# A change to a kernel

A Trainium2 kernel in Tile. Each change is traced through the code before it is run; then its result is given, and at the end why.

## The inputs

From the reference program:

~~~python
D_MODEL = 1024
BATCH = 1
SEQ = 2048
DEPTH = 1
GRID_W = 64
CTX_LEN = 256
ATT_HEADS = D_MODEL // 256
ATT_QK_DIM = 64
ATT_V_DIM = 2 * ATT_QK_DIM
ATT_WIDTH = ATT_HEADS * ATT_V_DIM
ATT_QK_WIDTH = ATT_HEADS * 2 * ATT_QK_DIM
LRU_WIDTH = D_MODEL - ATT_WIDTH
LRU_BLOCKS = 8
LRU_BLOCK_DIM = LRU_WIDTH // LRU_BLOCKS
LRU_C = 8.0
CONV_W = 4
CONV_LEFT = CONV_W // 2
IN_WIDTH = 2 * ATT_QK_WIDTH + ATT_WIDTH + 2 * LRU_WIDTH
FFN_HIDDEN = int(math.ceil(8 * D_MODEL / 3 / 256)) * 256
N_MOD = 6
Q_BLOCK = 128
ROPE_BASE = 10000.0
ROPE_FREQS = ATT_QK_DIM // 4
ATT_SCALE = ATT_QK_DIM ** -0.5
DEEPNORM_ALPHA = (2 * DEPTH) ** 0.25
DEEPNORM_BETA = (8 * DEPTH) ** -0.25
LN_EPS = 1e-6
RMS_EPS = 1e-5
kernel_name = 'hybrid_diffattn_rglru_block'
_first_inputs = setup_inputs
_narrow_inputs = setup_inputs
~~~

The reference program's inputs, by name, type and shape:

~~~text
x: float32 [1, 2048, 1024]
c: float32 [1, 1024]
ctx: float32 [1, 256, 1024]
c_ctx: float32 [1024]
w_ada: float32 [1, 1024, 6144]
b_ada: float32 [1, 6144]
w_in: float32 [1, 1024, 2560]
lam_q: float32 [1, 2, 64]
lam_k: float32 [1, 2, 64]
subln_g: float32 [1, 128]
conv_w: float32 [1, 4, 512]
conv_b: float32 [1, 512]
lru_w_gates: float32 [1, 2, 2, 8, 64, 64]
lru_b_gates: float32 [1, 2, 2, 8, 64]
lru_lambda: float32 [1, 2, 512]
w_out: float32 [1, 1024, 1024]
ln1_g: float32 [1, 1024]
ln1_b: float32 [1, 1024]
w_ffn_in: float32 [1, 1024, 5632]
w_ffn_out: float32 [1, 2816, 1024]
ln2_g: float32 [1, 1024]
ln2_b: float32 [1, 1024]
~~~

## The kernel

This version passes the check below. Parts that the changes do not touch are left out, as marked.

~~~python
import math
from contextlib import ExitStack
import numpy as np
import concourse.bass as bass
import concourse.tile as tile
from concourse import mybir
from concourse.masks import make_identity
from concourse._compat import with_exitstack
F32 = mybir.dt.float32
F32R = mybir.dt.float32r
AF = mybir.ActivationFunctionType
ALU = mybir.AluOpType
AX = mybir.AxisListType
PSUM = bass.MemoryType.PSUM
DRAM = bass.MemoryType.DRAM
P = 128
D = 1024
T = 2048
TC = 256
TA = T + TC
KD = D // P
NH = 4
NB = T // 512
NKT = TA // P
FH = 2816
NJ = FH // P
ALPHA = 2.0 ** 0.25
LN_EPS = 1e-6
RMS_EPS = 1e-5
# ... lines 30 to 32 left out
C_C = 0
# ... lines 34 to 39 left out
N_PRM = C_SUB + 1
@with_exitstack
def kernel_body(ctx: ExitStack, tc: tile.TileContext, x, cx, prm_d, w_ada, b_ada, w_in, lqk,
                      w_g, w_out, ln_d, w1, w2, cos_d, sin_d, out, dbg=None):
    nc = tc.nc
    V, S, G, PE = nc.vector, nc.scalar, nc.gpsimd, nc.tensor
    def as32(a):
        return a.bitcast(F32) if a.dtype == F32R else a
    def dma(o, i):
        nc.sync.dma_start(out=as32(o), in_=as32(i))
    dram = ctx.enter_context(tc.tile_pool(name="dram", bufs=1, space=DRAM))
    u_d = [dram.tile([P, TA], F32, tag=f"u{c}", name=f"u_d{c}") for c in range(4)]
    g_d = [dram.tile([P, T], F32, tag=f"g{c}", name=f"g_d{c}") for c in range(4)]
    hs_d = [dram.tile([P, T], F32, tag=f"hs{c}", name=f"hs_d{c}") for c in range(4)]
# ... lines 54 to 62 stand in the diff
    cp = ctx.enter_context(tc.tile_pool(name="cp", bufs=1))
    sm = ctx.enter_context(tc.tile_pool(name="sm", bufs=4))
    prm = cp.tile([P, N_PRM], F32, tag="prm", name="prm")
    dma(prm, prm_d)
    lqkb = cp.tile([P, 2, 2, 64], F32, tag="lqkb", name="lqkb")
    dma(lqkb, lqk.partition_broadcast(P))
    ident = cp.tile([P, P], F32, tag="ident", name="ident")
    make_identity(nc, ident)
    ones = cp.tile([P, 2], F32, tag="ones", name="ones")
# ... lines 72 to 81 stand in the diff
        t = sm.tile([P, n], F32, tag=f"{tag}t", name="rs_t")
        if wide:
            V.tensor_scalar(a, v, FMAX * 2.0 ** -64, 2.0 ** 64, ALU.min, ALU.mult)
            V.tensor_scalar(a, a, 1.0 / P, eps, ALU.mult, ALU.add)
            S.activation(y, a, AF.Sqrt, scale=2.0 ** -20)
            V.reciprocal(y, y)
            V.tensor_scalar(y, y, 2.0 ** -10, None, ALU.mult)
        else:
            V.tensor_scalar(a, v, eps, None, ALU.add)
            S.activation(y, a, AF.Sqrt)
            V.reciprocal(y, y)
        V.tensor_mul(t, a, y)
        V.tensor_mul(t, t, y)
        V.tensor_scalar(t, t, -0.5, 1.5, ALU.mult, ALU.add)
        V.tensor_mul(y, y, t)
        if wide:
            V.tensor_scalar(t, v, FMAX * 2.0 ** -64, None, ALU.is_le)
            V.tensor_mul(y, y, t)
        return y
    def ln_stats(src, mv, i):
        st = sm.tile([P, 2, 6], F32, tag="st", name="st")
        for g in range(2):
            V.bn_stats(st[:, g, :], src[:, g * 512:(g + 1) * 512])
        V.bn_aggr(mv[:, :, i], st)
    def mm3(ps, lh, ll, rh, rl, start, stop):
        PE.matmul(ps, lhsT=lh, rhs=rh, start=start, stop=False)
        PE.matmul(ps, lhsT=lh, rhs=rl, start=False, stop=False)
        PE.matmul(ps, lhsT=ll, rhs=rh, start=False, stop=stop)
    blocks = {"c": (T, TC), 0: (0, 512), 1: (512, 512), 2: (1024, 512), 3: (1536, 512)}
# ... lines 111 to 125 stand in the diff
                    dma(wa, w_ada[t * P:(t + 1) * P, 0:2 * D])
                    for n in range(4):
                        PE.matmul(pm[n][:2], lhsT=sc[:, t, :], rhs=wa[:, n * 512:(n + 1) * 512],
                                  start=(t == 0), stop=(t == KD - 1))
                mrow = ap_.tile([2, 2 * D], F32, tag="mrow", name="mrow", bufs=1)
                pt = psum("aux", "pmt")
                for n in range(4):
                    (V.tensor_copy if n % 2 else S.copy)(mrow[:, n * 512:(n + 1) * 512], pm[n][:2])
                    for i in range(4 * n, 4 * n + 4):
                        PE.transpose(pt[:, 2 * i:2 * i + 2], mrow[:, i * P:(i + 1) * P], ident[:2, :2])
# ... lines 136 to 181 stand in the diff
                ht = hts[b]
# ... lines 183 to 214 stand in the diff
                    xt = norm(order[n + 1])
# ... lines 216 to 232 stand in the diff
            e = cp.tile([P, 8], F32, tag="spe", name="spe")
            acc = cp.tile([P, 8], F32, tag="spacc", name="spacc")
            s_ = cp.tile([P, 8], F32, tag="sps", name="sps")
            V.tensor_scalar(nl, lam, -1.0, None, ALU.mult)
            V.tensor_tensor(e, lam, nl, ALU.max)
            S.activation(e, e, AF.Exp, scale=-1.0)
# ... lines 239 to 253 left out
            def lru(c):
                big = lambda nm: lp.tile([P, TA], F32, tag="big", name=nm, bufs=6)
                ub = lp.tile([P, T + TC + 5], F32, tag="big", name="ub", bufs=6)
# ... lines 257 to 261 left out
                gr = lp.tile([P, 4, P], F32, tag="ul", name="gr", bufs=1)
# ... lines 263 to 286 left out
                    uh = lp.tile([P, 512], F32R, tag="uh", name="uh", bufs=1)
                    ul = lp.tile([P, 512], F32R, tag="ul", name="ul", bufs=1)
# ... lines 289 to 296 left out
                HW = TA // 2
# ... lines 298 to 301 left out
                        ab = lp.tile([P, 2, HW], F32, tag="big", name="ab", bufs=6)
# ... lines 303 to 332 left out
            def lru_out(c):
                hs = lp.tile([P, T], F32, tag="big", name="hs", bufs=6)
                gg = lp.tile([P, T], F32, tag="big", name="gg", bufs=6)
                dma(hs, hs_d[c])
                dma(gg, g_d[c])
                S.activation(gg, gg, AF.Gelu_apprx_tanh)
                yield
                V.tensor_tensor(hs, hs, gg, ALU.mult)
                yield
                yh = lp.tile([P, T], F32R, tag="big", name="yh", bufs=6)
                yl = lp.tile([P, T], F32R, tag="big", name="yl", bufs=6)
# ... lines 344 to 379 stand in the diff
            bg = chain()
            state = {"hold": False, "g_done": False, "end": False}
            def pump(n):
                for _ in range(n):
                    if state["end"] or (state["hold"] and not state["g_done"]):
                        return
                    try:
                        if next(bg) == "drained":
                            state["hold"] = True
# ... lines 389 to 425 stand in the diff
                S.copy(hi, kf)
                G.tensor_tensor(lo, kf, hi.bitcast(F32), ALU.subtract)
                dst = k_d[c] if kind == "k" else q_d[c]
# ... lines 429 to 452 stand in the diff
    V.tensor_tensor(lamp, lqkb[:, 0], lqkb[:, 1], ALU.mult)
    V.tensor_reduce(lamb, lamp, AX.X, ALU.add)
    S.activation(lamb, lamb, AF.Exp)
    nlam = cp.tile([P, 1], F32, tag="nlam", name="nlam")
    sig = cp.tile([P, 1], F32, tag="sig", name="sig")
    V.tensor_tensor(nlam, lamb[:, 0:1], lamb[:, 1:2], ALU.subtract)
    V.tensor_scalar(nlam, nlam, LAM_INIT, -1.0, ALU.add, ALU.mult)
    V.tensor_scalar(nlam, nlam, 1.0e30, -1.0e30, ALU.min, ALU.max)
    V.tensor_scalar(sig, nlam, -1.0, None, ALU.mult)
    V.tensor_tensor(sig, sig, nlam, ALU.max)
# ... lines 463 to 470 stand in the diff
        def load_k(h, m):
            t = kp.tile([P, TA], F32R, tag="k", name="k", bufs=3)
            for part in range(2):
                dma(t[64 * part:64 * part + 64], k_d[h][part, 64 * m:64 * m + 64, :])
# ... lines 475 to 480 left out
        def load_q(h, b):
            t = kp.tile([P, 2, 2, 512], F32R, tag="q", name="q", bufs=2)
            for part in range(2):
                src = q_d[h][part, :, b * 512:(b + 1) * 512].rearrange("(m p) t -> p m t", p=64)
                for r in range(2):
                    dma(t[64 * r:64 * r + 64, :, part, :], src)
            qst[h, b] = t
        ath = {}
        def s_slots(h, b):
            if b == 0:
                load_k(h, 0)
# ... lines 492 to 498 stand in the diff
                es = []
                for m in range(2):
                    et = ep.tile([P, TA], F32, tag=f"e{m}", name=f"e{m}", bufs=3)
                    es.append(et)
                    for cc in range(3):
                        ps = psS.tile([P, 2, 512], F32, tag="s", name="ps_s")
                        for part in range(2):
                            for j in range(2):
                                c0 = (2 * cc + j) * 384
                                PE.matmul(ps[:, j, :384], lhsT=q[:, m, part, qt * P:(qt + 1) * P],
                                          rhs=kst[h, m][:, c0:c0 + 384], start=(part == 0), stop=(part == 1))
# ... lines 510 to 512 left out
                        if cc == 2:
                            V.tensor_reduce(nm[:, m:m + 1], mp[:, 3 * m:3 * m + 3], AX.X, ALU.min)
# ... lines 515 to 521 stand in the diff
                G.tensor_scalar(es[1], es[1], rr, 1.0, ALU.mult, ALU.mult)
                for g in range(3):
                    a = ep.tile([P, 768], F32, tag="a", name="a", bufs=16)
                    G.tensor_tensor(a, es[0][:, g * 768:(g + 1) * 768], es[1][:, g * 768:(g + 1) * 768], ALU.add)
                    ath[h, b, qt, g] = a
        def av_steps(h, b):
# ... lines 528 to 531 left out
            pend = None
            def av(j, ah, al):
                v = vst[h, j // 6]
                vh, vl = v[:, 0, j % 6], v[:, 1, j % 6]
# ... lines 536 to 538 left out
            for j in range(NKT):
# ... lines 540 to 549 left out
                pend = (j, ah, al)
                yield
            av(*pend)
            oh = ep.tile([P, 512], F32R, tag="oh", name="oh", bufs=2)
            ol = ep.tile([P, 512], F32R, tag="ol", name="ol", bufs=2)
            sq = ep.tile([P, 512], F32, tag="sq", name="sq", bufs=1)
# ... lines 556 to 568 stand in the diff
        avq = []
        def av_pump(n):
            while n > 0 and avq:
                try:
                    next(avq[0])
# ... lines 574 to 577 left out
        for n, (h, b) in enumerate(hb):
            if n + 1 < len(hb):
                load_q(*hb[n + 1])
            for s, _ in enumerate(s_slots(h, b)):
                if s == LAG and n > 0:
                    avq.append(av_steps(*hb[n - 1]))
                if avq:
                    credit += 19.0 / 24.0
                    while credit >= 1.0:
                        av_pump(1)
# ... lines 588 to 670 stand in the diff
            ln_stats(xt, mv, 0)
            rs = rsqrt(mv[:, 1], 1, LN_EPS, "l1")
# ... lines 673 to 684 stand in the diff
                ps = psX.tile([P, 512], F32, tag="x", name="ps_x")
                for i in range(4):
                    PE.transpose(ps[:, i * P:(i + 1) * P], xs[i][:, k * P:(k + 1) * P], ident)
                hf = tp.tile([P, 512], F32, tag="hf", name="hf4", bufs=2)
                S.activation(hf, ps, AF.Identity, bias=mod2[:, k:k + 1], scale=mod2[:, 8 + k:9 + k])
                hh = tp.tile([P, 512], F32R, tag="hh", name="hh", bufs=2)
                hl = tp.tile([P, 512], F32R, tag="hl", name="hl", bufs=2)
                S.copy(hh, hf)
# ... lines 693 to 826 stand in the diff
                src = t.bitcast(F32) if t.dtype == F32R else t
                dma(ap[i], src)
def _layout(i):
    f = lambda n: np.asarray(i[n])
    cc = np.stack([f("c")[0], f("c_ctx")]).reshape(2, KD, P).transpose(2, 1, 0).reshape(P, 16)
# ... lines 832 to 837 left out
    prm = np.concatenate([cc, bada, cw, cb, bg, lam, sub], axis=1)
    t = np.arange(T)
    row, col = (t // 64).astype(np.float32), (t % 64).astype(np.float32)
# ... lines 841 to 857 left out
def kernel(**inputs):
# ... lines 859 to 862 left out
    for name, a in _layout(inputs).items():
        a = np.ascontiguousarray(a)
        arrays[f"in_{name}"] = a
        args.append(nc.dram_tensor(f"in_{name}", a.shape, mybir.dt.from_np(a.dtype), kind="ExternalInput").ap())
# ... lines 867 to 871 left out
~~~

## The check

Each version is built for the chip and then run in the instruction-level simulator with its race detector on. The run must end, and the outputs must be finite and agree with the reference within bounds. A version can fail by a data race, a semaphore race, a deadlock, NaN or inf, wrong values, a read of memory that it has not written, or a refusal by the build. The simulator fills memory that was never written with NaN and refuses most reads of bytes that still belong to an earlier tile. Tile gives a tile its slot at its first write; tiles of one tag take their slots in the order in which the code first writes them, while other ready work may be reordered; a deadlock over slots is found when the kernel is built.

## Change 1, to the kernel above

~~~diff
--- before.py
+++ after.py
@@ -54,9 +54,8 @@
     k_d = [dram.tile([2, P, TA], F32R, tag=f"k{h}", name=f"k_d{h}") for h in range(NH)]
     q_d = [dram.tile([2, P, T], F32R, tag=f"q{h}", name=f"q_d{h}") for h in range(NH)]
     v_d = [dram.tile([2, P, NKT, P], F32R, tag=f"v{h}", name=f"v_d{h}") for h in range(NH)]
-    o_d = [dram.tile([2, P, T], F32R, tag=f"o{h}", name=f"o_d{h}") for h in range(NH)]
-    y_d = [dram.tile([2, P, T], F32R, tag=f"y{c}", name=f"y_d{c}") for c in range(4)]
-    ht_d = [dram.tile([P, 2, KD, 512], F32R, tag=f"ht{b}", name=f"ht_d{b}") for b in range(2)]
+    oy_d = [dram.tile([P, 2, 8, 512], F32R, tag=f"oy{b}", name=f"oy_d{b}") for b in range(NB)]
+    ht_d = [dram.tile([P, 2, KD, 512], F32R, tag=f"ht{b}", name=f"ht_d{b}") for b in range(3)]
     h2_d = [dram.tile([P, 2, KD, 512], F32R, tag=f"h2{b}", name=f"h2_d{b}") for b in range(NB)]
     x1_d = [dram.tile([P, D], F32, tag=f"x1{i}", name=f"x1_d{i}") for i in range(16)]
     mod_d = dram.tile([4, D], F32, tag="mod", name="mod_d")
@@ -72,10 +71,11 @@
     V.memset(ones, 1.0)
     neg1 = cp.tile([P, 1], F32, tag="neg1", name="neg1")
     V.memset(neg1, -1.0)
+    silc = cp.tile([P, KD], F32, tag="silc", name="silc")
     mod1 = cp.tile([P, 16, 2], F32, tag="mod1", name="mod1")
     mod2 = cp.tile([P, 16], F32, tag="mod2", name="mod2")
-    s0all = cp.tile([P, NH, 16], F32, tag="s0all", name="s0all")
-    ssall = cp.tile([P, NH, 16], F32, tag="ssall", name="ssall")
+    s0b = [cp.tile([P, NH, 4], F32, tag=f"s0b{b}", name=f"s0b{b}") for b in range(NB)]
+    ssb = [cp.tile([P, NH, 4], F32, tag=f"ssb{b}", name=f"ssb{b}") for b in range(NB)]
     def rsqrt(v, n, eps, tag, wide=False):
         a = sm.tile([P, n], F32, tag=f"{tag}a", name="rs_a")
         y = sm.tile([P, n], F32, tag=f"{tag}y", name="rs_y")
@@ -111,15 +111,30 @@
     with ExitStack() as s12:
         pp = s12.enter_context(tc.tile_pool(name="pp", bufs=4, space=PSUM))
         hp = s12.enter_context(tc.tile_pool(name="hp", bufs=2))
+        wp = s12.enter_context(tc.tile_pool(name="wp", bufs=4))
+        rp = s12.enter_context(tc.tile_pool(name="rp", bufs=2))
         def psum(tag, name):
             return pp.tile([P, 512], F32, tag=tag, name=name)
+        def new_ht():
+            return hp.tile([P, 2, KD, 512], F32R, tag="ht", name="ht")
+        def raw_w(c):
+            raw = wp.tile([P, KD, P], F32, tag="wraw", name="wraw", bufs=2)
+            dma(raw, w_in[c])
+            return raw
+        def prep_w(c):
+            raw = raw_w(c)
+            w = wp.tile([P, 2, KD, P], F32R, tag="w", name="w")
+            S.copy(w[:, 0], raw)
+            V.tensor_tensor(w[:, 1], raw, w[:, 0].bitcast(F32), ALU.subtract)
+            return w
         hts = {}
         with ExitStack() as s1:
-            xp = s1.enter_context(tc.tile_pool(name="xp", bufs=4))
+            xp = s1.enter_context(tc.tile_pool(name="xp", bufs=5))
             with ExitStack() as s0:
                 ap_ = s0.enter_context(tc.tile_pool(name="ada", bufs=3))
                 sc = ap_.tile([P, KD, 2], F32, tag="sc", name="sc", bufs=1)
                 S.activation(sc.rearrange("p a b -> p (a b)"), prm[:, C_C:C_C + 16], AF.Silu)
+                V.tensor_copy(silc, sc[:, :, 0])
                 pm = [psum("proj", f"pm{n}") for n in range(4)]
                 for t in range(KD):
                     wa = ap_.tile([P, 2 * D], F32, tag="wa", name="wa")
@@ -136,46 +151,60 @@
                 V.tensor_tensor(mod1, pt[:, :32].rearrange("p (a b) -> p a b", b=2),
                                 prm[:, C_BADA:C_BADA + 16].unsqueeze(2).to_broadcast([P, 16, 2]), ALU.add)
                 V.tensor_scalar(mod1[:, 8:16, :], mod1[:, 8:16, :], 1.0, None, ALU.add)
-            wp = s1.enter_context(tc.tile_pool(name="wp", bufs=1))
-            wu = wp.tile([P, 2, 4, KD, P], F32R, tag="wu", name="wu")
-            wv = wp.tile([P, 2, 4, KD, P], F32R, tag="wv", name="wv")
-            def load_w1(dst, i, c):
-                raw = xp.tile([P, KD, P], F32, tag="wraw", name="wraw", bufs=2)
-                dma(raw, w_in[c])
-                S.copy(dst[:, 0, i], raw)
-                G.tensor_tensor(dst[:, 1, i], raw, dst[:, 0, i].bitcast(F32), ALU.subtract)
+            vp = s1.enter_context(tc.tile_pool(name="vp", bufs=1))
+            wv = vp.tile([P, 2, 4, KD, P], F32R, tag="wv", name="wv")
+            def ada_rest():
+                for n in range(8):
+                    acc = vp.tile([P, 512], F32, tag="acc", name="adacc")
+                    for t2 in range(4):
+                        wa = vp.tile([P, 2, 512], F32, tag="wa", name="adaw", bufs=2)
+                        dma(wa, w_ada[t2 * 256:(t2 + 1) * 256, 2 * D + n * 512:2 * D + (n + 1) * 512]
+                            .rearrange("(t p) n -> p t n", p=P))
+                        for i in range(2):
+                            t = 2 * t2 + i
+                            if t == 0:
+                                V.tensor_scalar(acc, wa[:, 0], silc[:, 0:1], None, ALU.mult)
+                            else:
+                                V.scalar_tensor_tensor(acc, wa[:, i], silc[:, t:t + 1], acc, ALU.mult, ALU.add)
+                        yield
+                    ps = psum("aux", "ps_ada")
+                    PE.matmul(ps[:1], lhsT=ones[:, 0:1], rhs=acc, start=True, stop=True)
+                    row = vp.tile([1, 512], F32, tag="row", name="row")
+                    S.copy(row, ps[:1])
+                    dma(mod_d[n // 2:n // 2 + 1, (n % 2) * 512:(n % 2 + 1) * 512], row)
+                    yield
+            ada = ada_rest()
+            def ada_pump(n):
+                for _ in range(n):
+                    next(ada, None)
             def norm(b):
                 src = cx if b == "c" else x[blocks[b][0]:blocks[b][0] + 512]
                 n = blocks[b][1] // P
-                mv = xp.tile([P, 2, n], F32, tag="mv", name="mv", bufs=2)
+                mv = sm.tile([P, 2, 4], F32, tag="mv", name="mv", bufs=2)
                 xt = []
                 for i in range(n):
-                    t = xp.tile([P, D], F32, tag="x", name="x", bufs=5)
+                    t = xp.tile([P, D], F32, tag="x", name="x")
                     dma(t, src[i * P:(i + 1) * P])
                     ln_stats(t, mv, i)
                     xt.append(t)
-                rs = rsqrt(mv[:, 1], n, LN_EPS, "ln")
+                rs = rsqrt(mv[:, 1, :n], n, LN_EPS, "ln")
                 for i in range(n):
                     V.tensor_scalar(xt[i], xt[i], mv[:, 0, i:i + 1], rs[:, i:i + 1], ALU.subtract, ALU.mult)
                 return xt
             def lift(b, xt):
                 W = blocks[b][1]
                 w = 1 if b == "c" else 0
-                if b == "c":
-                    ht = hp.tile([P, 2, KD, TC], F32R, tag="htc", name="htc", bufs=1)
-                else:
-                    ht = hp.tile([P, 2, KD, 512], F32R, tag="ht", name="ht")
-                hts[b] = ht
+                ht = hts[b] = new_ht()
                 for k in range(KD):
                     ps = psum("aux", "ps_t")
                     for i, t in enumerate(xt):
                         PE.transpose(ps[:, i * P:(i + 1) * P], t[:, k * P:(k + 1) * P], ident)
-                    hf = xp.tile([P, W], F32, tag="hf", name="hf", bufs=2)
+                    hf = rp.tile([P, W], F32, tag="sh", name="hf")
                     S.activation(hf, ps[:, :W], AF.Identity, bias=mod1[:, k, w:w + 1],
                                  scale=mod1[:, 8 + k, w:w + 1])
-                    V.tensor_copy(ht[:, 0, k, :], hf)
-                    V.tensor_tensor(ht[:, 1, k, :], hf, ht[:, 0, k, :].bitcast(F32), ALU.subtract)
-                if b in (0, 1):
+                    V.tensor_copy(ht[:, 0, k, :W], hf)
+                    V.tensor_tensor(ht[:, 1, k, :W], hf, ht[:, 0, k, :W].bitcast(F32), ALU.subtract)
+                if b in (0, 1, 2):
                     dma(ht_d[b], ht)
             def proj_u(b):
                 t0, W = blocks[b]
@@ -183,32 +212,33 @@
                 for c in range(4):
                     ps = psum("proj", "ps_u")
                     for k in range(KD):
-                        mm3(ps[:, :W], wu[:, 0, c, k], wu[:, 1, c, k], ht[:, 0, k], ht[:, 1, k], k == 0, k == KD - 1)
-                    uo = xp.tile([P, W], F32, tag="uo", name="uo", bufs=2)
+                        mm3(ps[:, :W], wu[c][:, 0, k], wu[c][:, 1, k], ht[:, 0, k, :W], ht[:, 1, k, :W],
+                            k == 0, k == KD - 1)
+                    uo = rp.tile([P, W], F32, tag="kf", name="uo")
                     S.copy(uo, ps[:, :W])
                     dma(u_d[c][:, t0:t0 + W], uo)
+                    ada_pump(1)
             def proj_v(b):
                 t0, W = blocks[b]
                 ht = hts[b]
-                for i2 in range(W // 256):
-                    vh = xp.tile([P, 2, 512], F32R, tag="vh", name="vh", bufs=2)
-                    vl = xp.tile([P, 2, 512], F32R, tag="vl", name="vl", bufs=2)
-                    for i in range(2):
-                        ps = psum("proj", "ps_v")
-                        sl = slice((2 * i2 + i) * P, (2 * i2 + i + 1) * P)
-                        for k in range(KD):
-                            mm3(ps, ht[:, 0, k, sl], ht[:, 1, k, sl], wv[:, 0, :, k], wv[:, 1, :, k],
-                                k == 0, k == KD - 1)
-                        S.copy(vh[:, i], ps)
-                        V.tensor_tensor(vl[:, i], ps, vh[:, i].bitcast(F32), ALU.subtract)
-                    kt = t0 // P + 2 * i2
+                for i in range(W // P):
+                    vh = rp.tile([P, 512], F32R, tag="hi", name="vh")
+                    vl = rp.tile([P, 512], F32R, tag="lo", name="vl")
+                    ps = psum("proj", "ps_v")
+                    sl = slice(i * P, (i + 1) * P)
+                    for k in range(KD):
+                        mm3(ps, ht[:, 0, k, sl], ht[:, 1, k, sl], wv[:, 0, :, k], wv[:, 1, :, k],
+                            k == 0, k == KD - 1)
+                    S.copy(vh, ps)
+                    V.tensor_tensor(vl, ps, vh.bitcast(F32), ALU.subtract)
+                    kt = t0 // P + i
                     for h in range(NH):
-                        dma(v_d[h][0, :, kt:kt + 2, :], vh[:, :, h * P:(h + 1) * P])
-                        dma(v_d[h][1, :, kt:kt + 2, :], vl[:, :, h * P:(h + 1) * P])
-            order = [0, 1, "c", 2, 3]
+                        dma(v_d[h][0, :, kt, :], vh[:, h * P:(h + 1) * P])
+                        dma(v_d[h][1, :, kt, :], vl[:, h * P:(h + 1) * P])
+                    ada_pump(2)
+            order = [0, 1, 2, "c", 3]
             xt = norm(order[0])
-            for i in range(4):
-                load_w1(wu, i, 12 + i)
+            wu = [prep_w(12 + c) for c in range(4)]
             lift(order[0], xt)
             for n, b in enumerate(order):
                 if n + 1 < len(order):
@@ -216,17 +246,15 @@
                 proj_u(b)
                 if n == 0:
                     for i in range(4):
-                        load_w1(wv, i, 8 + i)
-                if n + 1 < len(order) and n != 2 and n != 1:
+                        raw = raw_w(8 + i)
+                        S.copy(wv[:, 0, i], raw)
+                        V.tensor_tensor(wv[:, 1, i], raw, wv[:, 0, i].bitcast(F32), ALU.subtract)
                     lift(order[n + 1], xt)
-                    proj_v(b)
-                else:
-                    proj_v(b)
-                    if n + 1 < len(order):
-                        lift(order[n + 1], xt)
+                proj_v(b)
+                if 0 < n and n + 1 < len(order):
+                    lift(order[n + 1], xt)
+            ada_pump(100)
         with ExitStack() as s2:
-            wp = s2.enter_context(tc.tile_pool(name="w2p", bufs=3))
-            rp = s2.enter_context(tc.tile_pool(name="rp", bufs=2))
             lp = s2.enter_context(tc.tile_pool(name="lp", bufs=1))
             lam = prm[:, C_LAM:C_LAM + 8]
             nl = cp.tile([P, 8], F32, tag="nl", name="nl")
@@ -344,36 +372,13 @@
                 S.copy(yh, hs)
                 yield
                 G.tensor_tensor(yl, hs, yh.bitcast(F32), ALU.subtract)
-                dma(y_d[c][0], yh)
-                yield
-                dma(y_d[c][1], yl)
-            def ada_rest():
-                sc = lp.tile([P, KD], F32, tag="sc2", name="sc2")
-                S.activation(sc, prm[:, C_C:C_C + 16:2], AF.Silu)
-                for n in range(8):
-                    acc = lp.tile([P, 512], F32, tag="uh", name="adacc", bufs=1)
-                    for t2 in range(2):
-                        wa = lp.tile([P, 4, 512], F32, tag="big", name="adaw", bufs=6)
-                        dma(wa, w_ada[t2 * 512:(t2 + 1) * 512, 2 * D + n * 512:2 * D + (n + 1) * 512]
-                            .rearrange("(t p) n -> p t n", p=P))
-                        for t in range(4):
-                            if t2 + t == 0:
-                                V.tensor_scalar(acc, wa[:, 0], sc[:, 0:1], None, ALU.mult)
-                            else:
-                                V.scalar_tensor_tensor(acc, wa[:, t], sc[:, 4 * t2 + t:4 * t2 + t + 1], acc,
-                                                       ALU.mult, ALU.add)
-                            if t % 2:
-                                yield
-                    ps = psum("aux", "ps_ada")
-                    PE.matmul(ps[:1], lhsT=ones[:, 0:1], rhs=acc, start=True, stop=True)
-                    row = lp.tile([1, 512], F32, tag="ul", name="row", bufs=1)
-                    S.copy(row, ps[:1])
-                    dma(mod_d[n // 2:n // 2 + 1, (n % 2) * 512:(n % 2 + 1) * 512], row)
+                for part, t in ((0, yh), (1, yl)):
+                    for b in range(NB):
+                        dma(oy_d[b][:, part, 4 + c, :], t[:, b * 512:(b + 1) * 512])
                     yield
             def chain():
                 for c in range(4):
                     yield from lru(c)
-                yield from ada_rest()
                 yield "drained"
                 for c in range(4):
                     yield from lru_out(c)
@@ -389,37 +394,31 @@
                     except StopIteration:
                         state["end"] = True
             tabs = {}
-            def load_tabs(half):
-                ct = rp.tile([P, 1024], F32, tag="ct", name="ct", bufs=1)
-                st = rp.tile([P, 1024], F32, tag="st_", name="st_", bufs=1)
-                dma(ct, cos_d[:, half * 1024:(half + 1) * 1024])
-                dma(st, sin_d[:, half * 1024:(half + 1) * 1024])
-                tabs["c"], tabs["s"] = ct, st
-            def prep_w(c):
-                raw = wp.tile([P, KD, P], F32, tag="wraw", name="wraw", bufs=1)
-                dma(raw, w_in[c])
-                wh = wp.tile([P, KD, P], F32R, tag="wh", name="wh")
-                wl = wp.tile([P, KD, P], F32R, tag="wl", name="wl")
-                S.copy(wh, raw)
-                G.tensor_tensor(wl, raw, wh.bitcast(F32), ALU.subtract)
-                return wh, wl
+            def load_tabs(b):
+                ct = rp.tile([P, 512], F32, tag="ct", name="ct")
+                st = rp.tile([P, 512], F32, tag="st_", name="st_")
+                dma(ct, cos_d[:, b * 512:(b + 1) * 512])
+                dma(st, sin_d[:, b * 512:(b + 1) * 512])
+                tabs[b] = ct, st
+            def load_ht(b):
+                hts[b] = new_ht()
+                dma(hts[b], ht_d[b])
             def proj(kind, c, b, w):
                 t0, W = blocks[b]
                 ht = hts[b]
                 ps = psum("proj", "ps_p")
                 for k in range(KD):
-                    mm3(ps[:, :W], w[0][:, k], w[1][:, k], ht[:, 0, k], ht[:, 1, k], k == 0, k == KD - 1)
+                    mm3(ps[:, :W], w[:, 0, k], w[:, 1, k], ht[:, 0, k, :W], ht[:, 1, k, :W], k == 0, k == KD - 1)
                 kf = rp.tile([P, W], F32, tag="kf", name="kf", bufs=2)
                 S.copy(kf, ps[:, :W])
                 if kind == "g":
                     dma(g_d[c][:, t0:t0 + W], kf)
                     return
                 if b != "c":
-                    r0 = t0 % 1024
                     sh = rp.tile([P, W], F32, tag="sh", name="sh", bufs=2)
                     V.stream_shuffle(sh, kf, SWAP)
-                    G.tensor_tensor(kf, kf, tabs["c"][:, r0:r0 + W], ALU.mult)
-                    V.tensor_tensor(sh, sh, tabs["s"][:, r0:r0 + W], ALU.mult)
+                    G.tensor_tensor(kf, kf, tabs[b][0], ALU.mult)
+                    V.tensor_tensor(sh, sh, tabs[b][1], ALU.mult)
                     V.tensor_tensor(kf, kf, sh, ALU.add)
                 hi = rp.tile([P, W], F32R, tag="hi", name="hi", bufs=2)
                 lo = rp.tile([P, W], F32R, tag="lo", name="lo", bufs=2)
@@ -429,24 +428,26 @@
                 dma(dst[0, :, t0:t0 + W], hi)
                 dma(dst[1, :, t0:t0 + W], lo)
             base = {"q": 0, "k": 4, "g": 16}
-            sweeps = [(k, c, [2, 3] + (["c"] if k == "k" else [])) for k in "kgq" for c in range(4)]
-            sweeps += [(k, c, [0, 1]) for k in "gkq" for c in range(4)]
-            load_tabs(1)
-            ws = [prep_w(base[sweeps[0][0]] + sweeps[0][1])]
-            for n, (kind, c, bl) in enumerate(sweeps):
-                if n + 1 < len(sweeps):
-                    ws.append(prep_w(base[sweeps[n + 1][0]] + sweeps[n + 1][1]))
-                if n == 12:
-                    for b in (0, 1):
-                        hts[b] = hp.tile([P, 2, KD, 512], F32R, tag="ht", name="ht")
-                        dma(hts[b], ht_d[b])
-                    load_tabs(0)
-                if n == 16:
+            plan = [("k", ["c", 3], [3], None), ("g", [3, 2], [], 2), ("q", [3, 2], [2], None),
+                    ("k", [2, 0], [0], 0), ("g", [0, 1], [], 1), ("q", [0, 1], [1], None), ("k", [1], [], None)]
+            chunks = [(kind, c) for kind, *_ in plan for c in range(4)]
+            ws = [prep_w(base[chunks[0][0]] + chunks[0][1])]
+            n = 0
+            for kind, bl, tb, hb_ in plan:
+                if hb_ is not None:
+                    load_ht(hb_)
+                for b in tb:
+                    load_tabs(b)
+                for c in range(4):
+                    n += 1
+                    if n < len(chunks):
+                        ws.append(prep_w(base[chunks[n][0]] + chunks[n][1]))
+                    w = ws.pop(0)
+                    for b in bl:
+                        proj(kind, c, b, w)
+                        pump(7)
+                if kind == "g" and 0 in bl:
                     state["g_done"] = True
-                w = ws.pop(0)
-                for b in bl:
-                    proj(kind, c, b, w)
-                    pump(8)
             pump(10 ** 6)
     lamb = cp.tile([P, 2], F32, tag="lamb", name="lamb")
     lamp = cp.tile([P, 2, 64], F32, tag="lamp", name="lamp")
@@ -463,8 +464,8 @@
     V.tensor_scalar(sig, sig, 1.0, None, ALU.max)
     V.reciprocal(sig, sig)
     with ExitStack() as s3:
+        ep = s3.enter_context(tc.tile_pool(name="ep", bufs=2))
         kp = s3.enter_context(tc.tile_pool(name="kp", bufs=1))
-        ep = s3.enter_context(tc.tile_pool(name="ep", bufs=2))
         psS = s3.enter_context(tc.tile_pool(name="psS", bufs=2, space=PSUM))
         psT = s3.enter_context(tc.tile_pool(name="psT", bufs=2, space=PSUM))
         kst, vst, qst = {}, {}, {}
@@ -492,7 +493,6 @@
                 load_k(h, 1)
             q = qst[h, b]
             for qt in range(4):
-                ti = 4 * b + qt
                 mp = sm.tile([P, 6], F32, tag="mp", name="mp")
                 nm = sm.tile([P, 2], F32, tag="nm", name="nm")
                 ss = sm.tile([P, 2], F32, tag="ss", name="ss")
@@ -515,7 +515,7 @@
                             S.activation(et, et, AF.Exp, bias=nm[:, m:m + 1], scale=-1.0,
                                          accum_out=ss[:, m:m + 1])
                         yield
-                V.tensor_copy(s0all[:, h, ti:ti + 1], ss[:, 0:1])
+                V.tensor_copy(s0b[b][:, h, qt:qt + 1], ss[:, 0:1])
                 rr = sm.tile([P, 1], F32, tag="rr", name="rr")
                 V.reciprocal(rr, ss[:, 1:2])
                 V.scalar_tensor_tensor(rr, rr, nlam, ss[:, 0:1], ALU.mult, ALU.mult)
@@ -556,13 +556,13 @@
             S.copy(oh, po)
             S.activation(sq, po, AF.Square, scale=sig)
             V.tensor_tensor(ol, po, oh.bitcast(F32), ALU.subtract)
-            dma(o_d[h][0, :, b * 512:(b + 1) * 512], oh)
-            dma(o_d[h][1, :, b * 512:(b + 1) * 512], ol)
+            dma(oy_d[b][:, 0, h, :], oh)
+            dma(oy_d[b][:, 1, h, :], ol)
             yield
             pss = psT.tile([P, 512], F32, tag="pt", name="pss", bufs=3)
             for qt in range(4):
                 PE.matmul(pss[:, qt:qt + 1], lhsT=sq[:, qt * P:(qt + 1) * P], rhs=ones[:, 0:1], start=True, stop=True)
-            V.tensor_copy(ssall[:, h, 4 * b:4 * b + 4], pss[:, :4])
+            V.tensor_copy(ssb[b][:, h, :], pss[:, :4])
         hb = [(h, b) for h in range(NH) for b in range(NB)]
         load_q(*hb[0])
         LAG = 6
@@ -588,83 +588,77 @@
                         credit -= 1.0
         avq.append(av_steps(*hb[-1]))
         av_pump(10 ** 6)
+    fe = ctx.enter_context(tc.tile_pool(name="fe", bufs=1, side="right"))
     with ExitStack() as s4:
         wp = s4.enter_context(tc.tile_pool(name="w4", bufs=1))
-        op = s4.enter_context(tc.tile_pool(name="op", bufs=2))
         tp = s4.enter_context(tc.tile_pool(name="tp", bufs=2))
         psW = s4.enter_context(tc.tile_pool(name="psW", bufs=3, space=PSUM))
         psX = s4.enter_context(tc.tile_pool(name="psX", bufs=2, space=PSUM))
-        bm = tp.tile([P, D], F32, tag="x", name="bm", bufs=4)
-        g1b = tp.tile([P, D], F32, tag="x", name="g1b", bufs=4)
+        xtile = lambda nm: tp.tile([P, D], F32, tag="x", name=nm, bufs=4)
+        bm, g1b = xtile("bm"), xtile("g1b")
         dma(g1b, mod_d[0:1, :].partition_broadcast(P))
         dma(bm, b_ada[2 * D:3 * D].partition_broadcast(P))
         dma(mod2, mod_d[1:3, :].rearrange("a (t p) -> p (a t)", p=P))
-        lg = wp.tile([P, D], F32, tag="lg", name="lg")
-        lb = wp.tile([P, D], F32, tag="lb", name="lb")
-        dma(lg, ln_d[0].partition_broadcast(P))
-        dma(lb, ln_d[1].partition_broadcast(P))
         V.tensor_tensor(g1b, g1b, bm, ALU.add)
         V.tensor_tensor(mod2, mod2, prm[:, C_BADA + 24:C_BADA + 40], ALU.add)
         V.tensor_scalar(mod2[:, 8:16], mod2[:, 8:16], 1.0, None, ALU.add)
         gs = cp.tile([P, 1], F32, tag="gs", name="gs")
         V.tensor_scalar(gs, prm[:, C_SUB:C_SUB + 1], 1.0 - LAM_INIT, None, ALU.mult)
-        f = cp.tile([P, NH * 16], F32, tag="hf_", name="hf_")
-        i0 = cp.tile([P, NH * 16], F32, tag="hi0", name="hi0")
-        ssf = ssall.rearrange("p a b -> p (a b)")
-        V.reciprocal(i0, s0all.rearrange("p a b -> p (a b)"))
         rsig = cp.tile([P, 1], F32, tag="rsig", name="rsig")
         V.reciprocal(rsig, sig)
-        V.tensor_scalar(f, i0, rsig, 2.0 ** -32, ALU.mult, ALU.mult)
-        V.tensor_scalar(f, f, 2.0 ** 63, None, ALU.min)
-        V.tensor_tensor(ssf, ssf, f, ALU.mult)
-        V.scalar_tensor_tensor(ssf, ssf, 2.0 ** 63, f, ALU.min, ALU.mult)
-        rh = rsqrt(ssf, NH * 16, RMS_EPS, "hd", wide=True)
-        rhs_ = cp.tile([P, NH * 16], F32, tag="rhs_", name="rhs_")
-        V.tensor_tensor(rhs_, rh, i0, ALU.mult)
-        woh = wp.tile([P, KD, D], F32R, tag="woh", name="woh")
-        wol = wp.tile([P, KD, D], F32R, tag="wol", name="wol")
+        wo = []
         for k in range(KD):
-            raw = tp.tile([P, D], F32, tag="x", name="woraw", bufs=4)
+            raw = xtile("woraw")
             dma(raw, w_out[k * P:(k + 1) * P, :])
             if k < 4:
                 V.scalar_tensor_tensor(raw, raw, gs, g1b, ALU.mult, ALU.mult)
             else:
                 V.tensor_tensor(raw, raw, g1b, ALU.mult)
-            S.copy(woh[:, k], raw)
-            (V if k % 2 else G).tensor_tensor(wol[:, k], raw, woh[:, k].bitcast(F32), ALU.subtract)
-        ob, yb = {}, {}
-        def load_oy(b):
-            o = op.tile([P, 2, NH, 512], F32R, tag="o", name="o")
-            y = op.tile([P, 2, 4, 512], F32R, tag="y", name="y")
+            w = wp.tile([P, 2, D], F32R, tag=f"wo{k}", name=f"wo{k}")
+            S.copy(w[:, 0], raw)
+            (V if k % 2 else G).tensor_tensor(w[:, 1], raw, w[:, 0].bitcast(F32), ALU.subtract)
+            wo.append(w)
+        lg = wp.tile([P, D], F32, tag="lg", name="lg")
+        lb = wp.tile([P, D], F32, tag="lb", name="lb")
+        dma(lg, ln_d[0].partition_broadcast(P))
+        dma(lb, ln_d[1].partition_broadcast(P))
+        def head_norm(b):
+            n = NH * 4
+            f = sm.tile([P, n], F32, tag="hn_f", name="hn_f")
+            i0 = sm.tile([P, n], F32, tag="hn_i", name="hn_i")
+            ssf = ssb[b].rearrange("p a b -> p (a b)")
+            V.reciprocal(i0, s0b[b].rearrange("p a b -> p (a b)"))
+            V.tensor_scalar(f, i0, rsig, 2.0 ** -32, ALU.mult, ALU.mult)
+            V.tensor_scalar(f, f, 2.0 ** 63, None, ALU.min)
+            V.tensor_tensor(ssf, ssf, f, ALU.mult)
+            V.scalar_tensor_tensor(ssf, ssf, 2.0 ** 63, f, ALU.min, ALU.mult)
+            rh = rsqrt(ssf, n, RMS_EPS, "hd", wide=True)
+            V.tensor_tensor(rh, rh, i0, ALU.mult)
+            return rh
+        def out_tile(b, i, rh, xs):
+            ti = 4 * b + i
+            oy = tp.tile([P, 2, 8, P], F32R, tag="oy", name="oy", bufs=2)
             for part in range(2):
-                for h in range(4):
-                    dma(o[:, part, h], o_d[h][part, :, b * 512:(b + 1) * 512])
-                    dma(y[:, part, h], y_d[h][part, :, b * 512:(b + 1) * 512])
-            ob[b], yb[b] = o, y
-        def out_tile(b, i, xs):
-            ti = 4 * b + i
-            sl = slice(i * P, (i + 1) * P)
-            xt = tp.tile([P, D], F32, tag="x", name="x4", bufs=4)
+                dma(oy[:, part], oy_d[b][:, part, :, i * P:(i + 1) * P])
+            xt = xtile("x4")
             dma(xt, x[ti * P:(ti + 1) * P, :])
             xv = xt.rearrange("p (a b) -> p a b", a=2)
-            G.tensor_scalar(xt, xt, ALPHA, 1.0, ALU.mult, ALU.mult)
+            S.mul(xt, xt, ALPHA)
             for g in range(5):
                 ps = psW.tile([P, 2, 512], F32, tag="w", name="ps_w")
-                src = ob[b] if g < 4 else yb[b]
-                ks = [g] if g < 4 else range(4)
+                ks = [g] if g < 4 else range(4, 8)
                 for kk in ks:
-                    kw = kk if g < 4 else kk + 4
-                    lh, ll = src[:, 0, kk, sl], src[:, 1, kk, sl]
+                    lh, ll = oy[:, 0, kk], oy[:, 1, kk]
                     st, en = kk == ks[0], kk == ks[-1]
                     for hf in range(2):
                         c = slice(hf * 512, (hf + 1) * 512)
-                        PE.matmul(ps[:, hf], lhsT=lh, rhs=woh[:, kw, c], start=st, stop=False)
-                        PE.matmul(ps[:, hf], lhsT=lh, rhs=wol[:, kw, c], start=False, stop=False)
+                        PE.matmul(ps[:, hf], lhsT=lh, rhs=wo[kk][:, 0, c], start=st, stop=False)
+                        PE.matmul(ps[:, hf], lhsT=lh, rhs=wo[kk][:, 1, c], start=False, stop=False)
                     for hf in range(2):
                         c = slice(hf * 512, (hf + 1) * 512)
-                        PE.matmul(ps[:, hf], lhsT=ll, rhs=woh[:, kw, c], start=False, stop=en)
+                        PE.matmul(ps[:, hf], lhsT=ll, rhs=wo[kk][:, 0, c], start=False, stop=en)
                 if g < 4:
-                    V.scalar_tensor_tensor(xv, ps, rhs_[:, 16 * g + ti:16 * g + ti + 1], xv, ALU.mult, ALU.add)
+                    V.scalar_tensor_tensor(xv, ps, rh[:, 4 * g + i:4 * g + i + 1], xv, ALU.mult, ALU.add)
                 else:
                     V.tensor_tensor(xv, ps, xv, ALU.add)
             mv = sm.tile([P, 2, 1], F32, tag="mv4", name="mv4")
@@ -673,12 +667,13 @@
             V.tensor_scalar(xt, xt, mv[:, 0], rs, ALU.subtract, ALU.mult)
             G.tensor_tensor(xt, xt, lg, ALU.mult)
             G.tensor_tensor(xt, xt, lb, ALU.add)
-            dma(x1_d[ti], xt)
             mw = sm.tile([P, 2, 1], F32, tag="mw4", name="mw4")
             ln_stats(xt, mw, 0)
             rs = rsqrt(mw[:, 1], 1, LN_EPS, "l2")
             xh = tp.tile([P, D], F32, tag="xh", name="xh", bufs=5)
             V.tensor_scalar(xh, xt, mw[:, 0], rs, ALU.subtract, ALU.mult)
+            S.mul(xt, xt, ALPHA)
+            dma(x1_d[ti], xt)
             xs.append(xh)
         def lift2(b, xs):
             for k in range(KD):
@@ -693,134 +688,126 @@
                 G.tensor_tensor(hl, hf, hh.bitcast(F32), ALU.subtract)
                 dma(h2_d[b][:, 0, k], hh)
                 dma(h2_d[b][:, 1, k], hl)
-        load_oy(0)
         prev = None
         for b in range(NB):
-            if b + 1 < NB:
-                load_oy(b + 1)
+            rh = head_norm(b)
             xs = []
             for i in range(4):
-                out_tile(b, i, xs)
+                out_tile(b, i, rh, xs)
                 if i == 0 and prev is not None:
                     lift2(b - 1, prev)
             prev = xs
         lift2(NB - 1, prev)
     with ExitStack() as s5:
-        hp = s5.enter_context(tc.tile_pool(name="hp5", bufs=2))
-        wp = s5.enter_context(tc.tile_pool(name="wp5", bufs=2))
-        tp = s5.enter_context(tc.tile_pool(name="tp5", bufs=2))
-        cp5 = s5.enter_context(tc.tile_pool(name="cp5", bufs=1))
+        hp = s5.enter_context(tc.tile_pool(name="hp5", bufs=1))
+        tp = s5.enter_context(tc.tile_pool(name="tp5", bufs=3))
         psA = s5.enter_context(tc.tile_pool(name="psA", bufs=2, space=PSUM))
         psB = s5.enter_context(tc.tile_pool(name="psB", bufs=4, space=PSUM))
-        g2b = cp5.tile([P, D], F32, tag="g2b", name="g2b")
-        lg = cp5.tile([P, D], F32, tag="lg5", name="lg5")
-        lb = cp5.tile([P, D], F32, tag="lb5", name="lb5")
+        h2, w1t, accs = {}, {}, {}
+        def load_h2(tb, s):
+            t = (hp if s else fe).tile([P, 2, KD, 512], F32R, tag="h2", name="h2")
+            dma(t, h2_d[2 * tb + s])
+            h2[tb, s] = t
+        def prep_w1(j):
+            for ab in range(2):
+                raw = fe.tile([P, KD, P], F32, tag="w1r", name="w1r")
+                dma(raw, w1[j, ab])
+                w = fe.tile([P, 2, KD, P], F32R, tag="w1", name="w1_", bufs=3)
+                S.copy(w[:, 0], raw)
+                V.tensor_tensor(w[:, 1], raw, w[:, 0].bitcast(F32), ALU.subtract)
+                w1t[ab] = w
+        load_h2(0, 0)
+        prep_w1(0)
+        load_h2(0, 1)
+        g2b = hp.tile([P, D], F32, tag="g2b", name="g2b")
+        lg = hp.tile([P, D], F32, tag="lg5", name="lg5")
+        lb = hp.tile([P, D], F32, tag="lb5", name="lb5")
         dma(g2b, mod_d[3:4, :].partition_broadcast(P))
         dma(lb, b_ada[5 * D:6 * D].partition_broadcast(P))
         V.tensor_tensor(g2b, g2b, lb, ALU.add)
         dma(lg, ln_d[2].partition_broadcast(P))
         dma(lb, ln_d[3].partition_broadcast(P))
-        h2, w1t, w2t, accs = {}, {}, {}, {}
-        def load_h2(tb, s):
-            t = hp.tile([P, 2, KD, 512], F32R, tag="h2", name="h2")
-            dma(t, h2_d[2 * tb + s])
-            h2[tb, s] = t
-        def prep_w1(j):
-            for ab in range(2):
-                raw = wp.tile([P, KD, P], F32, tag="w1r", name="w1r", bufs=2)
-                dma(raw, w1[j, ab])
-                wh = wp.tile([P, KD, P], F32R, tag="w1h", name="w1h", bufs=3)
-                wl = wp.tile([P, KD, P], F32R, tag="w1l", name="w1l", bufs=3)
-                S.copy(wh, raw)
-                V.tensor_tensor(wl, raw, wh.bitcast(F32), ALU.subtract)
-                w1t[ab] = (wh, wl)
         def prep_w2(j):
-            raw = wp.tile([P, D], F32, tag="w2r", name="w2r", bufs=1)
+            raw = tp.tile([P, D], F32, tag="w2r", name="w2r", bufs=1)
             dma(raw, w2[j * P:(j + 1) * P, :])
-            wh = wp.tile([P, D], F32R, tag="w2h", name="w2h")
-            wl = wp.tile([P, D], F32R, tag="w2l", name="w2l")
-            S.copy(wh, raw)
-            V.tensor_tensor(wl, raw, wh.bitcast(F32), ALU.subtract)
-            return wh, wl
+            G.tensor_tensor(raw, raw, g2b, ALU.mult)
+            w = tp.tile([P, 2, D], F32R, tag="w2", name="w2_")
+            S.copy(w[:, 0], raw)
+            V.tensor_tensor(w[:, 1], raw, w[:, 0].bitcast(F32), ALU.subtract)
+            return w
         def mm1(tb, s, wts, hid):
             h = h2[tb, s]
             pab = []
             for ab in range(2):
                 ps = psA.tile([P, 512], F32, tag=f"ab{ab}", name=f"ps_{ab}")
-                wh, wl = wts[ab]
+                w = wts[ab]
                 for k in range(KD):
-                    mm3(ps, wh[:, k], wl[:, k], h[:, 0, k], h[:, 1, k], k == 0, k == KD - 1)
+                    mm3(ps, w[:, 0, k], w[:, 1, k], h[:, 0, k], h[:, 1, k], k == 0, k == KD - 1)
                 pab.append(ps)
                 yield
-            sa = tp.tile([P, 512], F32, tag="sa", name="sa")
+            sa = tp.tile([P, 512], F32, tag="sa", name="sa", bufs=2)
             S.activation(sa, pab[0], AF.Silu)
             V.tensor_tensor(sa, sa, pab[1], ALU.mult)
             sl = slice(s * 512, (s + 1) * 512)
-            S.copy(hid[0][:, sl], sa)
-            V.tensor_tensor(hid[1][:, sl], sa, hid[0][:, sl].bitcast(F32), ALU.subtract)
-        def mm2_units(tb, j, hid, w):
+            S.copy(hid[:, 0, sl], sa)
+            V.tensor_tensor(hid[:, 1, sl], sa, hid[:, 0, sl].bitcast(F32), ALU.subtract)
+        def load_acc(tb):
             for i in range(8):
-                if j == 0:
-                    accs[tb, i] = tp.tile([P, D], F32, tag="acc", name="acc", bufs=8)
+                accs[tb, i] = tp.tile([P, D], F32, tag="acc", name="acc", bufs=8)
+                dma(accs[tb, i], x1_d[8 * tb + i])
+        def mm2_units(tb, hw, last):
+            for i in range(8):
                 acc = accs[tb, i]
                 sl = slice(i * P, (i + 1) * P)
                 for hf in range(2):
                     c = slice(hf * 512, (hf + 1) * 512)
                     ps = psB.tile([P, 512], F32, tag="f", name="ps_f")
-                    PE.matmul(ps, lhsT=hid[0][:, sl], rhs=w[0][:, c], start=True, stop=False)
-                    PE.matmul(ps, lhsT=hid[0][:, sl], rhs=w[1][:, c], start=False, stop=False)
-                    PE.matmul(ps, lhsT=hid[1][:, sl], rhs=w[0][:, c], start=False, stop=True)
-                    if j == 0:
-                        S.copy(acc[:, c], ps)
-                    else:
-                        V.tensor_tensor(acc[:, c], ps, acc[:, c], ALU.add)
+                    for n, (hid, w) in enumerate(hw):
+                        PE.matmul(ps, lhsT=hid[:, 0, sl], rhs=w[:, 0, c], start=(n == 0), stop=False)
+                        PE.matmul(ps, lhsT=hid[:, 0, sl], rhs=w[:, 1, c], start=False, stop=False)
+                        PE.matmul(ps, lhsT=hid[:, 1, sl], rhs=w[:, 0, c], start=False, stop=(n == len(hw) - 1))
+                    V.tensor_tensor(acc[:, c], ps, acc[:, c], ALU.add)
                     yield
-                if j == NJ - 1:
+                if last:
                     finish(tb, i)
         def finish(tb, i):
-            ti = 8 * tb + i
             acc = accs[tb, i]
-            xt = tp.tile([P, D], F32, tag="x1", name="x1", bufs=2)
-            dma(xt, x1_d[ti])
-            V.tensor_tensor(acc, acc, g2b, ALU.mult)
-            V.scalar_tensor_tensor(acc, xt, ALPHA, acc, ALU.mult, ALU.add)
             mv = sm.tile([P, 2, 1], F32, tag="mv5", name="mv5")
             ln_stats(acc, mv, 0)
             rs = rsqrt(mv[:, 1], 1, LN_EPS, "l5")
-            V.tensor_scalar(xt, acc, mv[:, 0], rs, ALU.subtract, ALU.mult)
-            G.tensor_tensor(xt, xt, lg, ALU.mult)
-            G.tensor_tensor(xt, xt, lb, ALU.add)
-            dma(out[ti * P:(ti + 1) * P, :], xt)
-        load_h2(0, 0)
-        load_h2(0, 1)
-        prep_w1(0)
+            V.tensor_scalar(acc, acc, mv[:, 0], rs, ALU.subtract, ALU.mult)
+            e = V if (tb, i) == (1, 7) else G
+            e.tensor_tensor(acc, acc, lg, ALU.mult)
+            e.tensor_tensor(acc, acc, lb, ALU.add)
+            dma(out[(8 * tb + i) * P:(8 * tb + i + 1) * P, :], acc)
         pend = None
         for tb in range(2):
+            held = []
             for j in range(NJ):
                 wts = dict(w1t)
-                w2s = prep_w2(j)
-                hid = [tp.tile([P, 1024], F32R, tag=f"hid{p_}", name=f"hid{p_}") for p_ in range(2)]
-                first = True
+                hid = tp.tile([P, 2, 1024], F32R, tag="hid", name="hid")
                 for s in range(2):
-                    for _ in mm1(tb, s, wts, hid):
+                    for n, _ in enumerate(mm1(tb, s, wts, hid)):
                         if pend is not None:
                             for _ in range(4):
                                 next(pend, None)
-                    if first:
-                        first = False
-                if pend is not None:
-                    for _ in pend:
-                        pass
+                if j == 0:
+                    load_acc(tb)
+                w2s = prep_w2(j)
                 if j == NJ - 1 and tb == 0:
                     for s in range(2):
                         load_h2(1, s)
                 if not (j == NJ - 1 and tb == 1):
                     prep_w1((j + 1) % NJ)
-                pend = mm2_units(tb, j, hid, w2s)
+                held.append((hid, w2s))
+                pend = None
+                if j < NJ - 3 or j == NJ - 1:
+                    pend = mm2_units(tb, held, j == NJ - 1)
+                    held = []
         for _ in pend:
             pass
     if dbg:
-        scr = {"u": u_d, "g": g_d, "hs": hs_d, "k": k_d, "q": q_d, "v": v_d, "o": o_d, "y": y_d,
+        scr = {"u": u_d, "g": g_d, "hs": hs_d, "k": k_d, "q": q_d, "v": v_d, "oy": oy_d,
                "h2": h2_d, "x1": x1_d, "mod": [mod_d], "ht": ht_d}
         for name, ap in dbg.items():
             for i, t in enumerate(scr[name]):
~~~

### Trace

1. Hunks in order.
 - Scratch: `o_d`, `y_d` become `oy_d[b]`; `ht_d` grows to 3; `s0all`/`ssall` split per block; `silc` added.
 - Projections: tags `w` (4), `wraw` (2), `ht` (2) shared by both stages; `ada_rest` moves into stage 1; order becomes 0, 1, 2, c, 3.
 - Stage 2: tables per block, a `plan` list, `lru_out` stores to `oy_d`.
 - Attention: `ep` before `kp`, per-block sums, `oy_d` stores.
 - Output stage: pool `fe` on the right side, `wo` per k, `head_norm` per block, `x1_d` stored pre-scaled by ALPHA.
 - FFN: `g2b` folded into w2, `acc` loaded from `x1_d`, last three j accumulated in one PSUM group, drain loop of `pend` removed.

2. Are the `ht` slots safe? There are two. Lifts run 0, 1, 2, c, 3; block 2 takes 0's slot after `proj_v(0)` and `proj_v(1)` are issued, c takes 1's, 3 takes 2's. Left at the end: c and 3. The plan reads k[c,3]; `load_ht(2)` evicts c; g[3,2], q[3,2]; `load_ht(0)` evicts 3; k[2,0]; `load_ht(1)` evicts 2; g[0,1], q[0,1], k[1]. Each evicted block has no later reader. Reloads of 0, 1, 2 read `ht_d[b]`, stored by `if b in (0, 1, 2)`. For c only `:W` columns are written and `proj` reads `:W`. Closed.

3. Do the tables and kinds cover all blocks? Tables load 3, 2, 0, 1 with two slots: 0 evicts 3 after q[3,2], 1 evicts 2 after k[2,0]. k covers c,3,2,0,1; g covers 3,2,0,1; q the same. `g_done` is set after g[0,1], the last g entry, so `lru_out` reads complete `g_d`. Closed.

4. Does `ada_rest` finish? It yields 8 × (4 + 1) = 40 times; the `ada_pump` calls in `proj_u` and `proj_v` already run it to its end inside `s1`, while `vp` is open, and `ada_pump(100)` would drain any remainder. `acc` at t == 0 is written by `tensor_scalar` before the accumulating ops; `silc` is filled before `s0` closes. `mod_d` rows 0 to 3 get both halves for n = 0..7. Closed.

5. `oy_d[b]` layout: heads go to index h 0..3, LRU to `4 + c`. `out_tile` reads `ks = [g]` or `range(4, 8)`, with `wo[kk]` rows the same. Columns `i * P` within 512 match block-local time. `rh` index `4 * g + i` matches `ssb[b][:, h, qt]` flattened. Closed.

6. Space. Output stage: `wo` 64 KiB, lg/lb 8, x 16, oy 16, xh 20, hf/hh/hl 12, total 136; `fe` holds h2 32 + w1r 4 + w1 24 = 60. Sum 196 KiB against about 208 KiB, which the Trainium skill's SBUF page gives as usable; `cp` and `sm` are small tiles of a few KiB, leaving a margin of about 4 KiB. FFN: hp 44 + tp (4 + 24 + 24 + 4 + 32 = 88) + 60 = 192 KiB. Stage 1 after `s0`: 64 + 40 + 24 + 20 + 44 = 192 KiB. PSUM in the FFN: psA 2 tags × 2 + psB 4 = 8 banks. Stage 2's hp/wp/rp total 128 KiB, where the old ones held 132, so it does not grow. Closed.

7. Does the ALPHA scale double? `S.mul(xt, xt, ALPHA)` precedes the `x1_d` store and follows the `ln_stats` and `xh` reads of `xt`. `finish` no longer scales. The value ALPHA·x1 + g2·ffn is kept, with w2's columns multiplied by `g2b`. Closed.

8. `held`: NJ = 22. For j = 0..18 each pend carries one pair; j = 19, 20 set pend to None; j = 21 makes a group of three. `hid` and `w2` have three slots: 18 in slot 0, 19 in 1, 20 in 2, 21 in 0. During j = 19 pend is 18's, all 16 units issued before hid 21 is first written. PSUM group: start only at n == 0, stop at the last. At tb = 1, j = 0 the next hid takes slot 1 of hid 19, while pend of tb = 0 still has 8 units to issue after that first write. Can it lock? The write is an ACT copy waiting for release; the later units need `psB`, `acc` and DVE only, and other ready work may be scheduled ahead. psA has 2 slots per tag and sa has 2, enough for both s halves. No cycle is seen.

9. How far does pend run? `mm1` yields once per ab, so 2 per s and 4 per j. At each yield, `for _ in range(4): next(pend, None)`, hence 16 calls per j. `mm2_units` yields 8 × 2 = 16 times. Call 1 stops at (i=0, hf=0), call 3 resumes after (0,1), passing `if last: finish(tb, 0)`. Call 16 stops at the yield of (i=7, hf=1). The code after that yield, `finish(tb, 7)`, needs a 17th call.

10. Who makes the 17th call? Before the change it was `for _ in pend: pass` inside the j loop, which is removed. The `n` from `enumerate` is unused, so no trip pumps more than 4. For non-last generators nothing lies past yield 16, which is harmless. For tb = 0, j = 21 the generator is last=True; it is pumped during tb = 1, j = 0, exactly 16 times. That trip then executes `pend = None` followed by `pend = mm2_units(tb, held, False)`. The old generator is dropped with `finish(0, 7)` unexecuted.

11. Does another line write those rows? The closing `for _ in pend` after both loops drains only the tb = 1 generator, so `finish(1, 7)` does run. The only store to `out` is in `finish`, at rows `(8 * tb + i) * P`. For (0, 7) that is rows 896 to 1023. `load_acc(1)` refills the eighth `acc` slot without storing. These 128 rows of `out` are never written.

12. Weighing: the missing store is certain on every schedule and stops neither build nor run. No instruction reads the unwritten rows; they are seen when the output is compared, where never-written memory is NaN. The slot crossing in step 8 is only a possible rival. The forecast is an output with non-finite rows 896 to 1023.

Verdict before the run: it produces NaN or inf (chance of passing: 4 in 100).

### Result

The version produced NaN or inf.

~~~text
output 0 (1, 2048, 1024): relative error nan (under 2e-2 is asked for); farthest at (0, 896, 0): nan for -1.7767773866653442; 131072 of 2097152 elements are not finite
~~~

## Trying a fix

Steps 9 to 11 found this: the dropped 17th `next` skips `finish(0, 7)`, giving first row 896 and 128 × 1024 = 131072 non-finite elements. The repair is to exhaust `pend` before it is replaced; here this is done before `load_acc(tb)`.

~~~diff
--- before.py
+++ after.py
@@ -792,4 +792,7 @@
                             for _ in range(4):
                                 next(pend, None)
+                if pend is not None:
+                    for _ in pend:
+                        pass
                 if j == 0:
                     load_acc(tb)
~~~

The drain runs `finish(0, 7)` and thereby stores rows 896 to 1023, before the eighth `acc` slot is refilled. For the non-last generators nothing follows the 16th yield, so nothing else is added. No tile or space is added. The `hid` slot crossing of step 8 already got through the build. The remaining risk is a value error that NaN hid in the relative error, which looks small. Chance of passing: 94 in 100.

The patched version passed the check.

The run confirms that the drain closes the fault: outputs are finite and agree with the reference (simulator only; the patched version was not run on a chip). It cures the fault, and of the change it takes back only the removal of the drain loop; the drain adds only `finish(0, 7)`. "No tile or space is added" is half false: `finish(0, 7)` makes small tiles such as `mv5`, in slots that `sm` already has, so only the space stays the same.

## Why change 1 failed

The rule is that of a Python generator: the code after a yield runs only on another `next`, and a generator that is replaced first never traces its tail. It comes from the code; the check's NaN fill makes the missing store visible.

Before the change, `for _ in pend: pass` in the j loop protected these lines. A chip would be harmed as well: no instruction writes those rows, so they would hold whatever lay there (not run).

The trace in hindsight. Steps 9 to 11 decided it, and they hold.

Step 8 is false in "the later units need `psB`, `acc` and DVE only": each unit issues matmuls on TensorE, and as this generator is last=True, `finish` between units also uses ACT (`AF.Sqrt` in `rsqrt`) and Pool (`lg`, `lb`).

Its doubt about a lock is settled for the build and simulator: the patched version keeps the same crossing, 8 units traced after the first write of the new `hid`, and it passes.

Step 6's "a few KiB" for `cp` and `sm` rested partly on left-out lines; the build accepted the sizes.

To carry over. When a change removes the loop that drains a generator, count its yields against the `next` calls and check what stands after the last yield, above all a store, before the generator is replaced.
